# A change to a kernel

A Trainium2 kernel in Tile for eight cores. Each change is traced through the code before it is run; then its result is given, and at the end why.

## The inputs

From the reference program:

~~~python
D_MODEL = 1024
BATCH = 1
SEQ = 1024
DEPTH = 2
N_META = 16
BLOCK = 128
META_PAD = BLOCK - N_META
RMS_EPS = 1e-6
NEG_INF = -1e30
LRU_WIDTH = D_MODEL // 2
LRU_HEADS = 8
LRU_BLOCK_W = LRU_WIDTH // LRU_HEADS
CONV_W = 4
LRU_C = 8.0
ATT_HEADS = 8
ATT_KV_HEADS = 2
ATT_HEAD_DIM = 64
WINDOW = 128
ROPE_THETA = 500000.0
ROT_DIM = ATT_HEAD_DIM // 4
Q_WIDTH = ATT_HEADS * ATT_HEAD_DIM
KV_WIDTH = ATT_KV_HEADS * ATT_HEAD_DIM
AB_IN_WIDTH = 2 * LRU_WIDTH + Q_WIDTH + 2 * KV_WIDTH
AB_OUT_WIDTH = LRU_WIDTH + Q_WIDTH
SPLIT_AB = (LRU_WIDTH, 2 * LRU_WIDTH, 2 * LRU_WIDTH + Q_WIDTH, 2 * LRU_WIDTH + Q_WIDTH + KV_WIDTH)
RET_HEADS = 4
RET_QK_DIM = D_MODEL // RET_HEADS
RET_V_DIM = 2 * D_MODEL // RET_HEADS
RET_THETA = 10000.0
RET_IN_WIDTH = 6 * D_MODEL
SPLIT_RET = (D_MODEL, 2 * D_MODEL, 4 * D_MODEL)
D_FF = -(-8 * D_MODEL // (3 * 256)) * 256
kernel_name = 'hybrid_rglru_swa_retention_block'
F32 = jnp.float32
~~~

The reference program's inputs, by name, type and shape, before any split over the cores:

~~~text
x: bfloat16 [1, 1024, 1024]
meta_tokens: bfloat16 [16, 1024]
mix_norm_ab: bfloat16 [1, 1024]
ab_w_in: bfloat16 [1, 1024, 1792]
lru_conv_w: bfloat16 [1, 4, 512]
lru_conv_b: bfloat16 [1, 512]
lru_w_a: bfloat16 [1, 8, 64, 64]
lru_b_a: bfloat16 [1, 8, 64]
lru_w_i: bfloat16 [1, 8, 64, 64]
lru_b_i: bfloat16 [1, 8, 64]
lru_lambda: bfloat16 [1, 512]
q_norm: bfloat16 [1, 64]
k_norm: bfloat16 [1, 64]
attn_sinks: bfloat16 [1, 8]
ab_w_out: bfloat16 [1, 1024, 1024]
mix_norm_ret: bfloat16 [1, 1024]
ret_w_in: bfloat16 [1, 1024, 6144]
ret_w_out: bfloat16 [1, 2048, 1024]
ffn_norm: bfloat16 [2, 1024]
ffn_w_gu: bfloat16 [2, 1024, 5632]
ffn_w_down: bfloat16 [2, 2816, 1024]
~~~

## The kernel

This version passes the check below. Parts that the changes do not touch are left out, as marked.

~~~python
from contextlib import ExitStack
import numpy as np
import ml_dtypes
import concourse.bass as bass
import concourse.tile as tile
from concourse import mybir
from concourse.kernels.custom_comms.mesh import (
    tile_mesh_allgather_device,
    tile_mesh_alltoall_device,
)
BF = mybir.dt.bfloat16
F32 = mybir.dt.float32
ACT = mybir.ActivationFunctionType
ALU = mybir.AluOpType
AX = mybir.AxisListType
GROUPS = [list(range(8))]
EPS = 1e-6
T = 1040
OWN = 130
NPBF = ml_dtypes.bfloat16
def input_shard_spec():
    return {}
def _tables():
# ... lines 24 to 27 left out
    for b in range(9):
        rows = np.arange(16) if b == 0 else np.arange(128)
        p = rows if b == 0 else 16 + 128 * (b - 1) + rows
        c, s = np.cos(ang[p]), np.sin(ang[p])
        att[rows, b, 0] = np.concatenate([c, c], -1)
        att[rows, b, 1] = np.concatenate([-s, s], -1)
    f_ret = 10000.0 ** (-np.arange(128) / 128.0)
    ang = f_ret[:, None] * np.concatenate([pos[16:], pos[:16]])[None, :]
    tp = np.concatenate([pos[16:], pos[:16]]) - 520.0
    c, s = np.cos(ang), np.sin(ang)
    ret = np.zeros((4, 128, 2, 2, T), np.float64)
    for h in range(4):
        lg = np.log1p(-(2.0 ** (-5.0 - h)))
        dq = np.exp(lg * tp)
        dk = np.exp(-lg * tp) / 16.0
        ret[h, :, 0, 0], ret[h, :, 0, 1] = c * dq, s * dq
        ret[h, :, 1, 0], ret[h, :, 1, 1] = c * dk, s * dk
    j = np.arange(128)
    cst = np.zeros((128, 512), np.float32)
    cst[:, 0:128] = np.eye(128)
    cst[:, 128:256] = np.where(j[None, :] > j[:, None], 0.0, -1e30)
    cst[:, 256:384] = np.where(j[None, :] <= j[:, None], 0.0, -1e30)
    cst[:, 384:512] = j[:, None] <= j[None, :]
    return att, ret.astype(NPBF), cst.astype(NPBF)
def kernel(tc, ins, outs):
    nc = tc.nc
    att_np, ret_np, cst_np = _tables()
    att_d = nc.inline_tensor(att_np, name="att_tab")
    ret_d = nc.inline_tensor(ret_np, name="ret_tab")
    cst_d = nc.inline_tensor(cst_np, name="cst_tab")
    pid = nc.sync.partition_id()
    pg = nc.gpsimd.partition_id()
    pa = nc.scalar.partition_id()
    es = ExitStack()
    with es:
        _body(tc, nc, ins, outs, att_d, ret_d, cst_d, pid, pg, pa, es)
def _body(tc, nc, ins, outs, att_d, ret_d, cst_d, pid, pg, pa, es):
    es.enter_context(nc.allow_non_contiguous_dma(reason="small parameter loads"))
    cp = es.enter_context(tc.sbuf_pool(name="const", bufs=1))
    wp = es.enter_context(tc.sbuf_pool(name="wring", bufs=1))
    ap = es.enter_context(tc.sbuf_pool(name="act", bufs=1))
    ph0 = ExitStack()
    p0 = ph0.enter_context(tc.sbuf_pool(name="ph0", bufs=1, side="right"))
    pp0 = ph0.enter_context(tc.psum_pool(name="psph0", bufs=1))
    x = ins["x"]
    mt = ins["meta_tokens"]
    wi = ins["ab_w_in"]
    cst = cp.tile([128, 512], BF, name="cst")
    nc.sync.dma_start(cst[:], cst_d[:, :])
    ident, mask, caus = cst[:, 0:128], cst[:, 128:384], cst[:, 384:512]
    wab = p0.tile([128, 8, 320], BF, name="wab")
    kv = pa // 4
    def pload(name, src):
        t = cp.tile([128, 8], BF, name=name + "_b")
        nc.scalar.dma_start(t[:], src.rearrange("(k p) -> p k", p=128))
        return t
    def pconv(name, t):
        f = cp.tile([128, 8], F32, name=name)
        nc.vector.tensor_copy(f[:], t[:])
        return f
    g_ab_b = pload("g_ab", ins["mix_norm_ab"][0, :])
    xm = p0.tile([19, 1024], BF, name="xm")
    nc.sync.dma_start(xm[0:16], mt[:, :])
    nc.sync.dma_start(xm[16:19], x[0, 509:512, :])
    ORDER = (1, 5, 2, 6, 3, 7, 4, 8)
    x_sb = {}
    for b in ORDER:
        x_sb[b] = p0.tile([128, 1024], BF, name="x_sb", tag="x_sb", bufs=4)
    def load_x(b):
        nc.sync.dma_start(x_sb[b][:], x[0, (b - 1) * 128:b * 128, :])
    for (o, off) in ((128, pa * 64 + 1024), (192, kv * 64 + 1536), (256, kv * 64 + 1664),
# ... lines 99 to 103 left out
    qkg_b = cp.tile([128, 128], BF, name="qkg_b")
    nc.sync.dma_start(qkg_b[:, 0:64], ins["q_norm"][0, :].partition_broadcast(128))
    nc.sync.dma_start(qkg_b[:, 64:128], ins["k_norm"][0, :].partition_broadcast(128))
    att_t = p0.tile([128, 9, 2, 16], F32, name="att_t")
    nc.sync.dma_start(att_t[:], att_d[:, :, :, :])
    vec_b = cp.tile([128, 9], BF, name="vec_b")
    wbd = cp.tile([128, 2, 128], BF, name="wbd")
# ... lines 111 to 121 left out
    for b in ORDER[2:]:
        load_x(b)
    g_f0_b = pload("g_f0", ins["ffn_norm"][0, :])
    g_rt_b = pload("g_rt", ins["mix_norm_ret"][0, :])
    g_f1_b = pload("g_f1", ins["ffn_norm"][1, :])
    xo = p0.tile([128, 1024], BF, name="xo")
    nc.sync.dma_start(xo[:], x[0, bass.ds(pid * 128, 128), :])
    xom = p0.tile([2, 1024], BF, name="xom")
    nc.sync.dma_start(xom[:], mt[bass.ds(pid * 2, 2), :])
    def wchunk():
        return wp.tile([128, 4096], BF, name="wchunk", tag="w8", bufs=13)
    ab_out = []
    wo = ins["ab_w_out"]
    for c in range(2):
        t = wchunk()
        v = t[:].rearrange("p (r n) -> p r n", r=4)
        nc.sync.dma_start(v[0:64], wo[0, c * 256:(c + 1) * 256, :].rearrange("(r p) n -> p r n", p=64))
        nc.sync.dma_start(v[64:128], wo[0, 512 + c * 256:512 + (c + 1) * 256, :].rearrange("(r p) n -> p r n", p=64))
        ab_out.append(v)
    def load_ffn(l):
        gu, dn = [], []
        src = ins["ffn_w_gu"][l].rearrange("(k p) n -> p k n", p=128)
        for c in range(11):
            t = wchunk()
            v = t[:].rearrange("p (k n) -> p k n", k=8)
            nc.sync.dma_start(v[:, :, 0:256], src[:, :, c * 256:(c + 1) * 256])
            nc.sync.dma_start(v[:, :, 256:512], src[:, :, 2816 + c * 256:2816 + (c + 1) * 256])
            gu.append(v)
        src = ins["ffn_w_down"][l].rearrange("(k p) n -> p k n", p=128)
        for c in range(6):
            t = wchunk()
            n = 4 if c < 5 else 2
            v = t[:].rearrange("p (k n) -> p k n", k=4)
            for i in range(0, n, 2):
                nc.sync.dma_start(v[:, i:i + 2], src[:, c * 4 + i:c * 4 + i + 2, :])
            dn.append(v)
        return gu, dn
    gu0, dn0 = load_ffn(0)
    rw = ins["ret_w_in"][0].rearrange("(k p) n -> p k n", p=128)
    hd = pid // 2
    rot = cp.tile([128, 2, 2, T], BF, name="rot")
    nc.sync.dma_start(rot[:], ret_d[bass.ds(hd, 1), :, :, :, :].rearrange("o p a b t -> p (o a) b t"))
    wqk = wchunk()[:].rearrange("p (k n) -> p k n", k=8)
    nc.sync.dma_start(wqk[:, :, 0:256], rw[:, :, bass.ds(hd * 256, 256)])
    nc.sync.dma_start(wqk[:, :, 256:512], rw[:, :, bass.ds(hd * 256 + 1024, 256)])
    wv = wchunk()[:].rearrange("p (k n) -> p k n", k=8)
    nc.sync.dma_start(wv[:, :, 0:256], rw[:, :, bass.ds(pid * 256 + 2048, 256)])
    wg = []
    for c in range(4):
        v = wchunk()[:].rearrange("p (k n) -> p k n", k=8)
        for i in range(2):
            nc.sync.dma_start(v[:, 4 * i:4 * i + 4], rw[:, 4 * i:4 * i + 4, 4096 + c * 512:4096 + (c + 1) * 512])
        wg.append(v)
    wro = []
    rsrc = ins["ret_w_out"][0].rearrange("(k p) n -> p k n", p=128)
    for c in range(4):
        v = wchunk()[:].rearrange("p (k n) -> p k n", k=4)
        for i in range(0, 4, 2):
            nc.sync.dma_start(v[:, i:i + 2], rsrc[:, c * 4 + i:c * 4 + i + 2, :])
        wro.append(v)
    gu1, dn1 = load_ffn(1)
    g_ab = pconv("g_ab", g_ab_b)
    W = p0.tile([128, 8, 448], BF, name="W")
    for k in range(8):
        nc.vector.tensor_scalar(W[:, k, 128:320], wab[:, k, 128:320], g_ab[:, k:k + 1], None, ALU.mult)
    for k in range(8):
        nc.vector.scalar_tensor_tensor(W[:, k, 320:448], wab[:, k, 128:256], g_ab[:, k:k + 1], W[:, k, 128:256], ALU.mult, ALU.subtract)
    for k in range(8):
        nc.gpsimd.tensor_scalar(W[:, k, 0:128], wab[:, k, 0:128], g_ab[:, k:k + 1], None, ALU.mult)
    qkg = cp.tile([128, 128], F32, name="qkg")
    nc.vector.tensor_copy(qkg[:], qkg_b[:])
    idf = cp.tile([128, 128], F32, name="idf")
    nc.vector.tensor_copy(idf[:], ident)
    ones = cp.tile([128, 128], BF, name="ones")
    nc.vector.memset(ones[:], 1.0)
    mhalf = cp.tile([128, 8], F32, name="mhalf")
    nc.vector.memset(mhalf[:], -0.5)
    eps_t = cp.tile([128, 1], F32, name="eps_t")
    nc.vector.memset(eps_t[:], EPS)
    vec = cp.tile([128, 9], F32, name="vec")
    hb = cp.tile([128, 2], F32, name="hb")
    nsink = cp.tile([128, 1], F32, name="nsink")
    sp = cp.tile([128, 8], F32, name="sp")
    ch = cp.tile([128, 2], F32, name="ch")
    dg = cp.tile([128, 4, 128], BF, name="dg")
    def params():
        nc.vector.tensor_copy(vec[:], vec_b[:])
        nc.vector.tensor_scalar(hb[:], vec[:, 1:3], 0.5, None, ALU.mult)
# ... lines 210 to 226 left out
    NL = 528
    y = ap.tile([128, 8, OWN], BF, name="y")
    hT = ap.tile([128, 8, OWN], F32, name="hT")
    xr = p0.tile([128, 3 + NL], BF, name="xr")
    nc.gpsimd.memset(xr[:, 0:19], 0.0)
    gb = p0.tile([128, NL], F32, name="gb", tag="gbhs")
    v_sb = p0.tile([128, 9, 64], BF, name="v_sb")
    qT = p0.tile([64, T], F32, name="qT")
    kT = p0.tile([64, T], F32, name="kT")
    xT = p0.tile([128, 9, 8, 128], BF, name="xT")
    xc = p0.tile([128, NL], BF, name="xc")
    th_a = p0.tile([128, NL], F32, name="th_a")
    th_i = p0.tile([128, NL], BF, name="th_i")
    a_t = p0.tile([128, NL], F32, name="a_t")
    m_t = p0.tile([128, NL], F32, name="m_t")
    gel = p0.tile([128, NL], BF, name="gel")
    def pst(shape, dt=F32, tag="pt", bufs=2):
        return pp0.tile(shape, dt, name="psb", tag=tag, bufs=bufs)
    def project(blocks, P):
        nb = len(blocks)
        b0 = blocks[0][0]
        qk = p0.tile([128, 2, 2, 64], F32, name="qk", tag="qk", bufs=2)
        st = p0.tile([128, 2, 2], F32, name="st", tag="st%d" % b0)
        for bi, (b, src) in enumerate(blocks):
            junk = p0.tile([128, 1024], BF, name="junk", tag="junk", bufs=1)
# ... lines 252 to 265 left out
        Q = P if b0 else 16
        n2 = nb * 2
        qf = qk[0:Q, 0:nb].rearrange("p b a d -> p (b a) d")
        sq = p0.tile([128, 4, 64], F32, name="sq", tag="sq", bufs=2)
        qr = p0.tile([128, 4], F32, name="qr", tag="qr", bufs=2)
# ... lines 271 to 276 left out
        r2 = p0.tile([128, 2, 2, 16], F32, name="r2", tag="r2", bufs=2)
        qv = qk[0:Q, 0:nb]
        bstep = 1 if nb == 1 else blocks[1][0] - b0
        def tab(i, lo, hi):
            t = att_t[0:Q, b0:b0 + (nb - 1) * bstep + 1:bstep, i, lo:hi]
            return t.unsqueeze(2).to_broadcast([Q, nb, 2, hi - lo])
# ... lines 283 to 299 left out
        for bi, (b, src) in enumerate(blocks):
# ... lines 301 to 303 left out
        rb = p0.tile([128, 2, 128], F32, name="rb", tag="rb", bufs=2)
# ... lines 305 to 315 left out
    def scores(blocks):
        nb = len(blocks)
        meta = blocks[0] == 0
        P = 16 if meta else 128
        asm = p0.tile([128, 5, 2], F32, name="asm", tag="asm", bufs=3)
        p_t = p0.tile([128, 2, 272], BF, name="p_t", tag="p_t", bufs=2)
        S, Ws = [], []
        for i, b in enumerate(blocks):
# ... lines 324 to 326 left out
            if meta:
                W_ = 16
                nc.tensor.matmul(sps[0:16, 0:16], ident[0:16, 0:16], mask[0:16, 128:144], start=True, stop=False, skip_group_check=True)
                nc.tensor.matmul(sps[0:16, 0:16], qT[:, 0:16], kT[:, 0:16], start=False, stop=True, skip_group_check=True)
            else:
                m0 = 128 if b == 1 else 0
                k0 = q0 if b == 1 else q0 - 128
                W_ = 16 + 256 - m0
# ... lines 335 to 342 left out
        A = asm[0:P, :, 0:nb]
# ... lines 344 to 349 left out
    def values(state):
        blocks, Ws, p_t = state
        nb = len(blocks)
        meta = blocks[0] == 0
        P = 16 if meta else 128
        pT = p0.tile([128, 2, 2, 128], BF, name="pT", tag="pT", bufs=2)
        pTm = p0.tile([16, 2, 128], BF, name="pTm", tag="pTm", bufs=2)
# ... lines 357 to 380 left out
    def lru(c0, c1):
        n = c1 - c0
        pt = pst([128, 512])
# ... lines 384 to 396 left out
        w0 = p0.tile([128, 272], F32, name="w0", tag="w0", bufs=1)
        for (p_, d0) in (((0, 64), c0), ((64, 128), max(c0, 16))):
# ... lines 399 to 405 left out
            nc.gpsimd.tensor_tensor(gel[sl, d0:c1], u_, g_, ALU.mult)
    def xblk(b):
        return (b, x_sb[b][:])
    project([(0, xm[:, :])], 19)
    params()
    project([xblk(1), xblk(5)], 128)
    s0 = scores([0])
# ... lines 413 to 428 left out
    hs = p0.tile([128, NL], F32, name="hs", tag="gbhs")
# ... lines 430 to 432 left out
    h0e = p0.tile([128, 1], F32, name="h0e")
# ... lines 434 to 446 left out
    for k in range(8):
        nc.tensor.transpose(tp[:, k, 0:2], xom[:, k * 128:(k + 1) * 128], ident[0:2, 0:2])
    nc.vector.tensor_copy(hT[:, :, 128:130], tp[:, :, 0:2])
    yall = ap.tile([128, 8, OWN], BF, name="yall")
    tile_mesh_alltoall_device(tc, yall[:], y[:], replica_groups=GROUPS)
    ph0.close()
    p1 = es.enter_context(tc.sbuf_pool(name="ph1", bufs=1, side="right", reuse_waits="tile"))
    pp = es.enter_context(tc.psum_pool(name="psph1", bufs=1))
    def ps(shape, dt=F32, tag="ps", bufs=7):
        return pp.tile(shape, dt, name="psb", tag=tag, bufs=bufs)
    g_f0, g_rt, g_f1 = pconv("g_f0", g_f0_b), pconv("g_rt", g_rt_b), pconv("g_f1", g_f1_b)
    sqt = p1.tile([128, 8, OWN], BF, name="sqt")
    def residual(d, pt, n, scale, gain, hg):
        if scale is not None:
            tmp = p1.tile([128, OWN], F32, name="rtmp", tag="rtmp", bufs=2)
            nc.vector.tensor_tensor(tmp[:, 0:n], pt, scale[:, 0:n], ALU.mult)
            nc.vector.tensor_tensor(hT[:, d, 0:n], hT[:, d, 0:n], tmp[:, 0:n], ALU.add)
        else:
            nc.vector.tensor_tensor(hT[:, d, 0:n], hT[:, d, 0:n], pt, ALU.add)
        nc.scalar.mul(hg[:, d, 0:n], hT[:, d, 0:n], gain[:, d:d + 1])
        nc.scalar.activation(sqt[:, d, 0:n], hT[:, d, 0:n], ACT.Square)
    def rstd(n, name):
        pt = ps([128, 512])
        for k in range(8):
            nc.tensor.matmul(pt[:, 0:n], ones[:], sqt[:, k, 0:n], start=(k == 0), stop=(k == 7))
        rs = p1.tile([128, OWN], F32, name=name)
        nc.scalar.activation(rs[:, 0:n], pt[:, 0:n], ACT.Sqrt, scale=1.0 / 1024, bias=eps_t[:])
        nc.vector.reciprocal(rs[:, 0:n], rs[:, 0:n])
        return rs
    def hidden(hg, rsf, gu, n):
        hid = p1.tile([128, 22, OWN], BF, name="hid", tag="hid", bufs=1)
        rs = None
        for c in range(11):
            pgt, put = ps([128, 2, 256]), ps([128, 2, 256])
            for (dst, o) in ((pgt, 0), (put, 256)):
                for i in range(2):
                    for k in range(8):
                        nc.tensor.matmul(dst[:, i, 0:n], gu[c][:, k, o + i * 128:o + (i + 1) * 128], hg[:, k, 0:n], start=(k == 0), stop=(k == 7))
            if rs is None:
                rs = rsf()
            gs = p1.tile([128, 2, OWN], F32, name="gs", tag="gsr", bufs=2)
            nc.vector.tensor_tensor(gs[:, :, 0:n], pgt[:, :, 0:n], rs[:, 0:n].unsqueeze(1).to_broadcast([128, 2, n]), ALU.mult)
            sg = p1.tile([128, 2, OWN], BF, name="sg", tag="sg", bufs=2)
            nc.scalar.activation(sg[:, :, 0:n], gs[:, :, 0:n], ACT.Silu)
            nc.vector.tensor_tensor(hid[:, 2 * c:2 * c + 2, 0:n], sg[:, :, 0:n], put[:, :, 0:n], ALU.mult)
        return hid, rs
    hg0 = p1.tile([128, 8, OWN], BF, name="hg0", tag="hg0")
    for d in range(8):
        pt = ps([128, 512])
        for r in range(8):
            nc.tensor.matmul(pt[:, 0:OWN], ab_out[r // 4][:, r % 4, d * 128:(d + 1) * 128], yall[:, r, :], start=(r == 0), stop=(r == 7))
        residual(d, pt[:, 0:OWN], OWN, None, g_f0, hg0)
    hid, rs0 = hidden(hg0, lambda: rstd(OWN, "rs0"), gu0, OWN)
    hgr = p1.tile([128, 8, OWN], BF, name="hgr")
    hall = [p1.tile([128, 8, 2, OWN], BF, name="hall%d" % i, tag="big%d" % i) for i in range(4)]
    for d in range(8):
        pt = ps([128, 512])
        for k in range(22):
            nc.tensor.matmul(pt[:, 0:OWN], dn0[k // 4][:, k % 4, d * 128:(d + 1) * 128], hid[:, k, :], start=(k == 0), stop=(k == 21))
        residual(d, pt[:, 0:OWN], OWN, rs0, g_rt, hgr)
        if d % 2 == 1:
            tile_mesh_allgather_device(tc, hall[d // 2][:].rearrange("p r k t -> p r (k t)"),
                                       hgr[:, d - 1:d + 1, :].rearrange("p k t -> p (k t)"),
                                       "R p f -> S p R f", replica_groups=GROUPS)
    rsr = rstd(OWN, "rsr")
    rall = p1.tile([128, 8, OWN], F32, name="rall", tag="tA")
    tile_mesh_allgather_device(tc, rall[:], rsr[:], "R p f -> S p R f", replica_groups=GROUPS)
    hm = p1.tile([128, 8, 16], BF, name="hm")
    for i in range(4):
        nc.vector.tensor_copy(hm[:, 2 * i:2 * i + 2].rearrange("p k (r t) -> p r k t", t=2), hall[i][:, :, :, 128:130])
    sgT = p1.tile([128, 16, 128], BF, name="sgT")
    def gate(c):
        pt = ps([128, 4, 128])
        for i in range(4):
            for k in range(8):
                nc.tensor.matmul(pt[:, i, :], wg[c][:, k, i * 128:(i + 1) * 128], hgr[:, k, 0:128], start=(k == 0), stop=(k == 7))
        gs = p1.tile([128, 4, 128], F32, name="gsr", tag="gsr", bufs=2)
        nc.vector.tensor_tensor(gs[:], pt[:], rsr[:, 0:128].unsqueeze(1).to_broadcast([128, 4, 128]), ALU.mult)
        nc.scalar.activation(sgT[:, c * 4:c * 4 + 4, :], gs[:], ACT.Silu)
    gate(0)
    gate(1)
    rx = rall[:, :, 0:128]
    rm = rall[:, :, 128:130]
    r2x = p1.tile([128, 8, OWN], F32, name="r2x", tag="tB")
    nc.vector.tensor_tensor(r2x[:], rall[:], rall[:], ALU.mult)
    for a in range(2):
        src = rall if a == 0 else r2x
        for i in range(2):
            nc.vector.tensor_tensor(rot[:, a, i, 0:1024].rearrange("p (r t) -> p r t", r=8), rot[:, a, i, 0:1024].rearrange("p (r t) -> p r t", r=8), src[:, :, 0:128], ALU.mult)
            nc.vector.tensor_tensor(rot[:, a, i, 1024:T].rearrange("p (r t) -> p r t", r=8), rot[:, a, i, 1024:T].rearrange("p (r t) -> p r t", r=8), src[:, :, 128:130], ALU.mult)
    qkr = p1.tile([128, 2, 2, T], BF, name="qkr")
    for (s0, ns, d0, n) in ((0, 8, 1024, 16), (0, 4, 0, 512), (4, 4, 512, 512)):
        for a in range(2):
            raw = p1.tile([128, 2, 512], BF, name="raw", tag="raw", bufs=2)
            for hh in range(2):
                pt = ps([128, 512])
                for k in range(8):
                    nc.tensor.matmul(pt[:, 0:n], wqk[:, k, a * 256 + hh * 128:a * 256 + (hh + 1) * 128],
                                     hm[:, k, :] if n == 16 else hall[k // 2][:, s0:s0 + ns, k % 2, 0:128], start=(k == 0), stop=(k == 7))
                nc.scalar.copy(raw[:, hh, 0:n], pt[:, 0:n])
            u = p1.tile([128, 2, 512], BF, name="u", tag="u", bufs=2)
            cs, sn = rot[:, a, 0, d0:d0 + n], rot[:, a, 1, d0:d0 + n]
            q1, q2 = raw[:, 0, 0:n], raw[:, 1, 0:n]
            nc.vector.tensor_tensor(u[:, 0, 0:n], q2, sn, ALU.mult)
            nc.vector.tensor_tensor(u[:, 1, 0:n], q1, sn, ALU.mult)
            nc.vector.tensor_tensor(q1, q1, cs, ALU.mult)
            nc.vector.tensor_tensor(q2, q2, cs, ALU.mult)
            nc.vector.tensor_tensor(qkr[:, a, 0, d0:d0 + n], q1, u[:, 0, 0:n], ALU.subtract)
            nc.vector.tensor_tensor(qkr[:, a, 1, d0:d0 + n], q2, u[:, 1, 0:n], ALU.add)
    vr = p1.tile([128, 9, 256], BF, name="vr", tag="tC")
    kt = p1.tile([128, 9, 2, 128], BF, name="kt", tag="tD")
    for c in range(9):
        P = 16 if c == 0 else 128
        d0 = 1024 if c == 0 else (c - 1) * 128
        pt = ps([128, 512])
        for k in range(8):
            lh = hm[:, k, :] if c == 0 else hall[k // 2][:, c - 1, k % 2, 0:128]
            nc.tensor.matmul(pt[0:P, 0:256], lh, wv[:, k, 0:256], start=(k == 0), stop=(k == 7))
        nc.scalar.copy(vr[0:P, c, :], pt[0:P, 0:256])
        tk = ps([128, 2, 128], BF)
        for hh in range(2):
            nc.tensor.transpose(tk[0:P, hh, :], qkr[:, 1, hh, d0:d0 + P], ident)
        nc.scalar.copy(kt[0:P, c], tk[0:P])
    ot = p1.tile([128, 8, 2, 128], BF, name="ot", tag="tB")
    stp = pp.tile([128, 2, 256], F32, name="stp", tag="st", bufs=1)
    for c in range(9):
        P = 16 if c == 0 else 128
        d0 = 1024 if c == 0 else (c - 1) * 128
        if c > 0:
            stb = p1.tile([128, 2, 256], BF, name="stb", tag="stb", bufs=2)
            nc.scalar.copy(stb[:], stp[:])
            sp_ = ps([128, 512])
            for hh in range(2):
                nc.tensor.matmul(sp_[:, 0:128], qkr[:, 1, hh, d0:d0 + 128], qkr[:, 0, hh, d0:d0 + 128], start=(hh == 0), stop=(hh == 1))
            sT = p1.tile([128, 128], BF, name="sT", tag="sT", bufs=2)
# ... lines 582 to 592 left out
    oall = p1.tile([128, 8, 2, 128], BF, name="oall", tag="tA")
# ... lines 594 to 596 left out
    so = p1.tile([128, 16, 128], BF, name="so", tag="tC")
    og = p1.tile([128, 16, 128], BF, name="og", tag="tD")
# ... lines 599 to 601 left out
    pt = ps([128, 4, 128])
# ... lines 603 to 605 left out
    rh = p1.tile([128, 4, 128], F32, name="rh")
    nc.scalar.activation(rh[:], pt[:], ACT.Sqrt, scale=1.0 / 512, bias=eps_t[:])
    nc.vector.reciprocal(rh[:], rh[:])
    rb = p1.tile([128, 4, 128], BF, name="rb")
    nc.vector.tensor_copy(rb[:], rh[:])
    for h in range(4):
        nc.vector.tensor_tensor(og[:, 4 * h:4 * h + 4, :], og[:, 4 * h:4 * h + 4, :], rb[:, h, :].unsqueeze(1).to_broadcast([128, 4, 128]), ALU.mult)
    hg1 = p1.tile([128, 8, OWN], BF, name="hg1", tag="hg0")
    for d in range(8):
        pt = ps([128, 512])
        for k in range(16):
            nc.tensor.matmul(pt[:, 0:128], wro[k // 4][:, k % 4, d * 128:(d + 1) * 128], og[:, k, :], start=(k == 0), stop=(k == 15))
        residual(d, pt[:, 0:128], 128, None, g_f1, hg1)
    hid, rs1 = hidden(hg1, lambda: rstd(128, "rs1"), gu1, 128)
    rtok = p1.tile([128, 1], F32, name="rtok")
    pt = ps([128, 512])
    for k in range(8):
        nc.tensor.matmul(pt[:, 0:1], sqt[:, k, 0:128], ones[:, 0:1], start=(k == 0), stop=(k == 7))
    nc.vector.tensor_scalar(rtok[:], pt[:, 0:1], 1.0 / 1024, EPS, ALU.mult, ALU.add)
    nc.gpsimd.tensor_tensor(rtok[:], rtok[:], mhalf[:, 0:1], ALU.pow)
    htok = p1.tile([128, 1024], F32, name="htok", tag="tB")
    for q in range(2):
        pt = ps([128, 512])
        for i in range(4):
            nc.tensor.transpose(pt[:, i * 128:(i + 1) * 128], hT[:, q * 4 + i, 0:128], idf[:])
        nc.scalar.copy(htok[:, q * 512:(q + 1) * 512], pt[:])
    res = p1.tile([128, 1024], BF, name="res")
    NQ = 4
    w = 1024 // NQ
    for q in range(NQ):
        pt = ps([128, 512])
        for k in range(22):
            nc.tensor.matmul(pt[:, 0:w], hid[:, k, 0:128], dn1[k // 4][:, k % 4, q * w:(q + 1) * w], start=(k == 0), stop=(k == 21))
        nc.vector.scalar_tensor_tensor(res[:, q * w:(q + 1) * w], pt[:, 0:w], rtok[:], htok[:, q * w:(q + 1) * w], ALU.mult, ALU.add)
        ro = p1.tile([128, 8, w], BF, name="ro%d" % q, tag="big%d" % q)
        tile_mesh_allgather_device(tc, ro[:], res[:, q * w:(q + 1) * w], "R p f -> S p R f", replica_groups=GROUPS)
        nc.sync.dma_start(outs[0][0, :, q * w:(q + 1) * w].rearrange("(r p) n -> p r n", p=128), ro[:])
~~~

## The check

Each version is built for the chip and then run in the instruction-level simulator with its race detector on. The run must end, and the outputs must be finite and agree with the reference within bounds. A version can fail by a data race, a semaphore race, a deadlock, NaN or inf, wrong values, a read of memory that it has not written, or a refusal by the build. The simulator fills memory that was never written with NaN and refuses most reads of bytes that still belong to an earlier tile. Tile gives a tile its slot at its first write; tiles of one tag take their slots in the order in which the code first writes them, while other ready work may be reordered; a deadlock over slots is found when the kernel is built.

## Change 1, to the kernel above

~~~diff
--- before.py
+++ after.py
@@ -7,6 +7,13 @@
 from concourse.kernels.custom_comms.mesh import (
     tile_mesh_allgather_device,
     tile_mesh_alltoall_device,
+)
+from concourse.kernels.custom_comms.operand import DstId, remote_transfer
+from concourse.libnrt import (
+    TRN2_NUM_CORES_PER_NODE as NODE,
+    PhysicalAddress,
+    get_dma_mask_from_physical,
+    logical_to_physical_core_id,
 )
 BF = mybir.dt.bfloat16
 F32 = mybir.dt.float32
@@ -35,13 +42,13 @@
     ang = f_ret[:, None] * np.concatenate([pos[16:], pos[:16]])[None, :]
     tp = np.concatenate([pos[16:], pos[:16]]) - 520.0
     c, s = np.cos(ang), np.sin(ang)
-    ret = np.zeros((4, 128, 2, 2, T), np.float64)
+    ret = np.zeros((8, 128, 2, T), np.float64)
     for h in range(4):
         lg = np.log1p(-(2.0 ** (-5.0 - h)))
         dq = np.exp(lg * tp)
         dk = np.exp(-lg * tp) / 16.0
-        ret[h, :, 0, 0], ret[h, :, 0, 1] = c * dq, s * dq
-        ret[h, :, 1, 0], ret[h, :, 1, 1] = c * dk, s * dk
+        ret[2 * h, :, 0], ret[2 * h, :, 1] = c * dq, s * dq
+        ret[2 * h + 1, :, 0], ret[2 * h + 1, :, 1] = c * dk, s * dk
     j = np.arange(128)
     cst = np.zeros((128, 512), np.float32)
     cst[:, 0:128] = np.eye(128)
@@ -61,6 +68,37 @@
     es = ExitStack()
     with es:
         _body(tc, nc, ins, outs, att_d, ret_d, cst_d, pid, pg, pa, es)
+def _peers(n_sends, logical, phys_of, ranks):
+    me = phys_of[logical]
+    out, taken, per = [], 0, 16 // n_sends
+    for r in ranks:
+        dst = phys_of[logical - logical % 8 + r]
+        free = get_dma_mask_from_physical(me, dst) & ~taken
+        mask = sum(1 << e for e in [e for e in range(16) if free >> e & 1][:per])
+        assert bin(mask).count("1") == per
+        taken |= mask
+        out.append((dst, mask))
+    return out
+def _pair_send(tc, out, in_, slots=None):
+    table = {}
+    for parity in (0, 1):
+        phys_of = [logical_to_physical_core_id(l, parity, trn_type="TRN2") for l in range(NODE)]
+        for l in range(NODE):
+            ranks = [(l % 8) ^ 1] + ([l % 8] if slots else [])
+            table[parity, phys_of[l]] = (l % 2, _peers(len(ranks), l, phys_of, ranks))
+    alike = all(table[0, p] == table[1, p] for p in range(NODE))
+    n_eng = 16
+    with tc.collective(replica_groups=GROUPS, shared_outs=[out], sems=1, alternate_barrier_sems=True) as cc:
+        for arm in tc.SwitchCoreId([mybir.EngineType.Pool], n=NODE if alike else 4 * NODE):
+            par, sends = table[arm.node_id_4 & 1, arm.pa.phys]
+            dst = slots(par) if slots else out
+            transfers = []
+            for phys, mask in sends:
+                pa = PhysicalAddress.from_phys(phys)
+                transfers.append(remote_transfer(dst_ids=[DstId(rid=pa.rid, pnc=pa.pnc)], dma_engine_mask=mask,
+                                                 remote_sem=cc.sems[0].sem, src=in_, dst=dst))
+            cc.remote_dma_fused(transfers)
+        cc.wait_inc(cc.sems[0], 8 * 2 if slots else n_eng, acquire=[out])
 def _body(tc, nc, ins, outs, att_d, ret_d, cst_d, pid, pg, pa, es):
     es.enter_context(nc.allow_non_contiguous_dma(reason="small parameter loads"))
     cp = es.enter_context(tc.sbuf_pool(name="const", bufs=1))
@@ -128,58 +166,80 @@
     nc.sync.dma_start(xo[:], x[0, bass.ds(pid * 128, 128), :])
     xom = p0.tile([2, 1024], BF, name="xom")
     nc.sync.dma_start(xom[:], mt[bass.ds(pid * 2, 2), :])
-    def wchunk():
-        return wp.tile([128, 4096], BF, name="wchunk", tag="w8", bufs=13)
-    ab_out = []
+    f = pid % 2
+    hd = pid // 2
+    RING = 13
+    loads = []
+    def chunk(fill):
+        box = []
+        def go():
+            t = wp.tile([128, 4096], BF, name="wchunk", tag="w8", bufs=RING)
+            box.append(fill(t))
+        loads.append(go)
+        return box
+    def pump(n=1):
+        for _ in range(n):
+            if loads:
+                loads.pop(0)()
     wo = ins["ab_w_out"]
-    for c in range(2):
-        t = wchunk()
-        v = t[:].rearrange("p (r n) -> p r n", r=4)
-        nc.sync.dma_start(v[0:64], wo[0, c * 256:(c + 1) * 256, :].rearrange("(r p) n -> p r n", p=64))
-        nc.sync.dma_start(v[64:128], wo[0, 512 + c * 256:512 + (c + 1) * 256, :].rearrange("(r p) n -> p r n", p=64))
-        ab_out.append(v)
-    def load_ffn(l):
-        gu, dn = [], []
-        src = ins["ffn_w_gu"][l].rearrange("(k p) n -> p k n", p=128)
-        for c in range(11):
-            t = wchunk()
-            v = t[:].rearrange("p (k n) -> p k n", k=8)
-            nc.sync.dma_start(v[:, :, 0:256], src[:, :, c * 256:(c + 1) * 256])
-            nc.sync.dma_start(v[:, :, 256:512], src[:, :, 2816 + c * 256:2816 + (c + 1) * 256])
-            gu.append(v)
-        src = ins["ffn_w_down"][l].rearrange("(k p) n -> p k n", p=128)
-        for c in range(6):
-            t = wchunk()
-            n = 4 if c < 5 else 2
+    def f_out(c):
+        def fill(t):
+            v = t[:].rearrange("p (r n) -> p r n", r=4)
+            nc.sync.dma_start(v[0:64], wo[0, c * 256:(c + 1) * 256, :].rearrange("(r p) n -> p r n", p=64))
+            nc.sync.dma_start(v[64:128], wo[0, 512 + c * 256:512 + (c + 1) * 256, :].rearrange("(r p) n -> p r n", p=64))
+            return v
+        return fill
+    def f_gu(l, c):
+        def fill(t):
+            n = 256 if c < 5 else 128
+            v = t[:, 0:16 * n].rearrange("p (k n) -> p k n", k=8)
+            src = ins["ffn_w_gu"][l].rearrange("(k p) n -> p k n", p=128)
+            for i in range(2):
+                nc.sync.dma_start(v[:, :, i * n:(i + 1) * n], src[:, :, bass.ds(f * 1408 + (i * 2816 + c * 256), n)])
+            return v
+        return fill
+    def f_dn(l, c):
+        def fill(t):
+            n = 4 if c < 2 else 3
             v = t[:].rearrange("p (k n) -> p k n", k=4)
             for i in range(0, n, 2):
-                nc.sync.dma_start(v[:, i:i + 2], src[:, c * 4 + i:c * 4 + i + 2, :])
-            dn.append(v)
-        return gu, dn
-    gu0, dn0 = load_ffn(0)
+                m = min(2, n - i)
+                nc.sync.dma_start(v[:, i:i + m], ins["ffn_w_down"][l, bass.ds(f * 1408 + (c * 4 + i) * 128, m * 128), :].rearrange("(k p) n -> p k n", p=128))
+            return v
+        return fill
     rw = ins["ret_w_in"][0].rearrange("(k p) n -> p k n", p=128)
-    hd = pid // 2
-    rot = cp.tile([128, 2, 2, T], BF, name="rot")
-    nc.sync.dma_start(rot[:], ret_d[bass.ds(hd, 1), :, :, :, :].rearrange("o p a b t -> p (o a) b t"))
-    wqk = wchunk()[:].rearrange("p (k n) -> p k n", k=8)
-    nc.sync.dma_start(wqk[:, :, 0:256], rw[:, :, bass.ds(hd * 256, 256)])
-    nc.sync.dma_start(wqk[:, :, 256:512], rw[:, :, bass.ds(hd * 256 + 1024, 256)])
-    wv = wchunk()[:].rearrange("p (k n) -> p k n", k=8)
-    nc.sync.dma_start(wv[:, :, 0:256], rw[:, :, bass.ds(pid * 256 + 2048, 256)])
-    wg = []
-    for c in range(4):
-        v = wchunk()[:].rearrange("p (k n) -> p k n", k=8)
-        for i in range(2):
-            nc.sync.dma_start(v[:, 4 * i:4 * i + 4], rw[:, 4 * i:4 * i + 4, 4096 + c * 512:4096 + (c + 1) * 512])
-        wg.append(v)
-    wro = []
+    def f_qkv(t):
+        v = t[:].rearrange("p (k n) -> p k n", k=8)
+        nc.sync.dma_start(v[:, :, 0:256], rw[:, :, bass.ds(hd * 256 + f * 1024, 256)])
+        nc.sync.dma_start(v[:, :, 256:512], rw[:, :, bass.ds(pid * 256 + 2048, 256)])
+        return v
+    def f_g(c):
+        def fill(t):
+            v = t[:].rearrange("p (k n) -> p k n", k=8)
+            for i in range(2):
+                nc.sync.dma_start(v[:, 4 * i:4 * i + 4], rw[:, 4 * i:4 * i + 4, 4096 + c * 512:4096 + (c + 1) * 512])
+            return v
+        return fill
     rsrc = ins["ret_w_out"][0].rearrange("(k p) n -> p k n", p=128)
-    for c in range(4):
-        v = wchunk()[:].rearrange("p (k n) -> p k n", k=4)
-        for i in range(0, 4, 2):
-            nc.sync.dma_start(v[:, i:i + 2], rsrc[:, c * 4 + i:c * 4 + i + 2, :])
-        wro.append(v)
-    gu1, dn1 = load_ffn(1)
+    def f_ro(c):
+        def fill(t):
+            v = t[:].rearrange("p (k n) -> p k n", k=4)
+            for i in range(0, 4, 2):
+                nc.sync.dma_start(v[:, i:i + 2], rsrc[:, c * 4 + i:c * 4 + i + 2, :])
+            return v
+        return fill
+    ab_out = [chunk(f_out(c)) for c in range(2)]
+    gu0 = [chunk(f_gu(0, c)) for c in range(6)]
+    dn0 = [chunk(f_dn(0, c)) for c in range(3)]
+    wg01 = [chunk(f_g(c)) for c in range(2)]
+    wqkv = chunk(f_qkv)
+    wg = wg01 + [chunk(f_g(c)) for c in range(2, 4)]
+    wro = [chunk(f_ro(c)) for c in range(4)]
+    gu1 = [chunk(f_gu(1, c)) for c in range(6)]
+    dn1 = [chunk(f_dn(1, c)) for c in range(3)]
+    rot = cp.tile([128, 2, T], BF, name="rot")
+    pump(RING)
+    nc.sync.dma_start(rot[:], ret_d[bass.ds(pid, 1), :, :, :].rearrange("o p b t -> p (o b) t"))
     g_ab = pconv("g_ab", g_ab_b)
     W = p0.tile([128, 8, 448], BF, name="W")
     for k in range(8):
@@ -473,36 +533,64 @@
         nc.scalar.activation(rs[:, 0:n], pt[:, 0:n], ACT.Sqrt, scale=1.0 / 1024, bias=eps_t[:])
         nc.vector.reciprocal(rs[:, 0:n], rs[:, 0:n])
         return rs
-    def hidden(hg, rsf, gu, n):
-        hid = p1.tile([128, 22, OWN], BF, name="hid", tag="hid", bufs=1)
+    def swiglu_up(hg, hn, rsf, send, gu, n):
+        hid = p1.tile([128, 2, 11, OWN], BF, name="hid", tag="hid", bufs=1)
         rs = None
-        for c in range(11):
-            pgt, put = ps([128, 2, 256]), ps([128, 2, 256])
-            for (dst, o) in ((pgt, 0), (put, 256)):
-                for i in range(2):
-                    for k in range(8):
-                        nc.tensor.matmul(dst[:, i, 0:n], gu[c][:, k, o + i * 128:o + (i + 1) * 128], hg[:, k, 0:n], start=(k == 0), stop=(k == 7))
-            if rs is None:
-                rs = rsf()
-            gs = p1.tile([128, 2, OWN], F32, name="gs", tag="gsr", bufs=2)
-            nc.vector.tensor_tensor(gs[:, :, 0:n], pgt[:, :, 0:n], rs[:, 0:n].unsqueeze(1).to_broadcast([128, 2, n]), ALU.mult)
-            sg = p1.tile([128, 2, OWN], BF, name="sg", tag="sg", bufs=2)
-            nc.scalar.activation(sg[:, :, 0:n], gs[:, :, 0:n], ACT.Silu)
-            nc.vector.tensor_tensor(hid[:, 2 * c:2 * c + 2, 0:n], sg[:, :, 0:n], put[:, :, 0:n], ALU.mult)
+        for s in range(2):
+            src = hg if s == 0 else hn
+            for c in range(6):
+                nb = 2 if c < 5 else 1
+                w = gu[c][0]
+                pgt, put = ps([128, 2, 256]), ps([128, 2, 256])
+                for (dst, o) in ((pgt, 0), (put, nb * 128)):
+                    for i in range(nb):
+                        for k in range(8):
+                            nc.tensor.matmul(dst[:, i, 0:n], w[:, k, o + i * 128:o + (i + 1) * 128], src[:, k, 0:n], start=(k == 0), stop=(k == 7))
+                if rs is None:
+                    rs = rsf()
+                    send(rs)
+                sg = p1.tile([128, 2, OWN], BF, name="sg", tag="sg", bufs=2)
+                if s == 0:
+                    gs = p1.tile([128, 2, OWN], F32, name="gs", tag="gsr", bufs=2)
+                    nc.vector.tensor_tensor(gs[:, 0:nb, 0:n], pgt[:, 0:nb, 0:n], rs[:, 0:n].unsqueeze(1).to_broadcast([128, nb, n]), ALU.mult)
+                    nc.scalar.activation(sg[:, 0:nb, 0:n], gs[:, 0:nb, 0:n], ACT.Silu)
+                else:
+                    nc.scalar.activation(sg[:, 0:nb, 0:n], pgt[:, 0:nb, 0:n], ACT.Silu)
+                    pump()
+                nc.vector.tensor_tensor(hid[:, s, 2 * c:2 * c + nb, 0:n], sg[:, 0:nb, 0:n], put[:, 0:nb, 0:n], ALU.mult)
         return hid, rs
+    def sender(gain, hnr, n):
+        def send(rs):
+            hns = p1.tile([128, 8, OWN], BF, name="hns", tag="hns")
+            for d in range(8):
+                nc.vector.scalar_tensor_tensor(hns[:, d, 0:n], hT[:, d, 0:n], gain[:, d:d + 1], rs[:, 0:n], ALU.mult, ALU.mult)
+            _pair_send(tc, hnr[:], hns[:])
+        return send
     hg0 = p1.tile([128, 8, OWN], BF, name="hg0", tag="hg0")
     for d in range(8):
         pt = ps([128, 512])
         for r in range(8):
-            nc.tensor.matmul(pt[:, 0:OWN], ab_out[r // 4][:, r % 4, d * 128:(d + 1) * 128], yall[:, r, :], start=(r == 0), stop=(r == 7))
+            nc.tensor.matmul(pt[:, 0:OWN], ab_out[r // 4][0][:, r % 4, d * 128:(d + 1) * 128], yall[:, r, :], start=(r == 0), stop=(r == 7))
         residual(d, pt[:, 0:OWN], OWN, None, g_f0, hg0)
-    hid, rs0 = hidden(hg0, lambda: rstd(OWN, "rs0"), gu0, OWN)
+    pump(2)
+    hnr = p1.tile([128, 8, OWN], BF, name="hnr", tag="hnr")
+    hid, rs0 = swiglu_up(hg0, hnr, lambda: rstd(OWN, "rs0"), sender(g_f0, hnr, OWN), gu0, OWN)
+    snd = p1.tile([128, 8, OWN], F32, name="snd", tag="snd")
+    rcv = p1.tile([128, 8, OWN], F32, name="rcv", tag="tC")
+    for d in range(8):
+        pt = ps([128, 512])
+        for k in range(11):
+            nc.tensor.matmul(pt[:, 0:OWN], dn0[k // 4][0][:, k % 4, d * 128:(d + 1) * 128], hid[:, 1, k, :], start=(k == 0), stop=(k == 10))
+        nc.scalar.copy(snd[:, d, :], pt[:, 0:OWN])
+        if d % 4 == 3:
+            _pair_send(tc, rcv[:, d - 3:d + 1, :], snd[:, d - 3:d + 1, :])
     hgr = p1.tile([128, 8, OWN], BF, name="hgr")
     hall = [p1.tile([128, 8, 2, OWN], BF, name="hall%d" % i, tag="big%d" % i) for i in range(4)]
     for d in range(8):
         pt = ps([128, 512])
-        for k in range(22):
-            nc.tensor.matmul(pt[:, 0:OWN], dn0[k // 4][:, k % 4, d * 128:(d + 1) * 128], hid[:, k, :], start=(k == 0), stop=(k == 21))
+        for k in range(11):
+            nc.tensor.matmul(pt[:, 0:OWN], dn0[k // 4][0][:, k % 4, d * 128:(d + 1) * 128], hid[:, 0, k, :], start=(k == 0), stop=(k == 10))
+        nc.vector.tensor_tensor(hT[:, d, :], hT[:, d, :], rcv[:, d, :], ALU.add)
         residual(d, pt[:, 0:OWN], OWN, rs0, g_rt, hgr)
         if d % 2 == 1:
             tile_mesh_allgather_device(tc, hall[d // 2][:].rearrange("p r k t -> p r (k t)"),
@@ -511,6 +599,7 @@
     rsr = rstd(OWN, "rsr")
     rall = p1.tile([128, 8, OWN], F32, name="rall", tag="tA")
     tile_mesh_allgather_device(tc, rall[:], rsr[:], "R p f -> S p R f", replica_groups=GROUPS)
+    pump(3)
     hm = p1.tile([128, 8, 16], BF, name="hm")
     for i in range(4):
         nc.vector.tensor_copy(hm[:, 2 * i:2 * i + 2].rearrange("p k (r t) -> p r k t", t=2), hall[i][:, :, :, 128:130])
@@ -519,54 +608,64 @@
         pt = ps([128, 4, 128])
         for i in range(4):
             for k in range(8):
-                nc.tensor.matmul(pt[:, i, :], wg[c][:, k, i * 128:(i + 1) * 128], hgr[:, k, 0:128], start=(k == 0), stop=(k == 7))
+                nc.tensor.matmul(pt[:, i, :], wg[c][0][:, k, i * 128:(i + 1) * 128], hgr[:, k, 0:128], start=(k == 0), stop=(k == 7))
         gs = p1.tile([128, 4, 128], F32, name="gsr", tag="gsr", bufs=2)
         nc.vector.tensor_tensor(gs[:], pt[:], rsr[:, 0:128].unsqueeze(1).to_broadcast([128, 4, 128]), ALU.mult)
         nc.scalar.activation(sgT[:, c * 4:c * 4 + 4, :], gs[:], ACT.Silu)
+        pump()
     gate(0)
     gate(1)
-    rx = rall[:, :, 0:128]
-    rm = rall[:, :, 128:130]
-    r2x = p1.tile([128, 8, OWN], F32, name="r2x", tag="tB")
-    nc.vector.tensor_tensor(r2x[:], rall[:], rall[:], ALU.mult)
-    for a in range(2):
-        src = rall if a == 0 else r2x
-        for i in range(2):
-            nc.vector.tensor_tensor(rot[:, a, i, 0:1024].rearrange("p (r t) -> p r t", r=8), rot[:, a, i, 0:1024].rearrange("p (r t) -> p r t", r=8), src[:, :, 0:128], ALU.mult)
-            nc.vector.tensor_tensor(rot[:, a, i, 1024:T].rearrange("p (r t) -> p r t", r=8), rot[:, a, i, 1024:T].rearrange("p (r t) -> p r t", r=8), src[:, :, 128:130], ALU.mult)
+    rm = p1.tile([128, 16], F32, name="rm")
+    nc.vector.tensor_copy(rm[:].rearrange("p (r t) -> p r t", t=2), rall[:, :, 128:130])
+    for i in range(2):
+        nc.vector.tensor_tensor(rot[:, i, 0:1024].rearrange("p (r t) -> p r t", r=8), rot[:, i, 0:1024].rearrange("p (r t) -> p r t", r=8), rall[:, :, 0:128], ALU.mult)
+        nc.vector.tensor_tensor(rot[:, i, 1024:T], rot[:, i, 1024:T], rm[:], ALU.mult)
+    prt = ps([128, 512])
+    nc.tensor.matmul(prt[0:16, 0:1], rm[0:1, :], idf[0:1, 0:1], start=True, stop=True)
+    for s in range(8):
+        nc.tensor.matmul(prt[:, 1 + s:2 + s], rall[0:1, s, 0:128], idf[0:1, 0:1], start=True, stop=True)
+    rt = p1.tile([128, 9], F32, name="rt")
+    nc.vector.tensor_copy(rt[:, 1:9], prt[:, 1:9])
+    nc.vector.tensor_copy(rt[0:16, 0:1], prt[0:16, 0:1])
+    qkm = p1.tile([128, 2, T], BF, name="qkm", tag="snd")
     qkr = p1.tile([128, 2, 2, T], BF, name="qkr")
+    wqk = wqkv[0]
     for (s0, ns, d0, n) in ((0, 8, 1024, 16), (0, 4, 0, 512), (4, 4, 512, 512)):
-        for a in range(2):
-            raw = p1.tile([128, 2, 512], BF, name="raw", tag="raw", bufs=2)
-            for hh in range(2):
-                pt = ps([128, 512])
-                for k in range(8):
-                    nc.tensor.matmul(pt[:, 0:n], wqk[:, k, a * 256 + hh * 128:a * 256 + (hh + 1) * 128],
-                                     hm[:, k, :] if n == 16 else hall[k // 2][:, s0:s0 + ns, k % 2, 0:128], start=(k == 0), stop=(k == 7))
-                nc.scalar.copy(raw[:, hh, 0:n], pt[:, 0:n])
-            u = p1.tile([128, 2, 512], BF, name="u", tag="u", bufs=2)
-            cs, sn = rot[:, a, 0, d0:d0 + n], rot[:, a, 1, d0:d0 + n]
-            q1, q2 = raw[:, 0, 0:n], raw[:, 1, 0:n]
-            nc.vector.tensor_tensor(u[:, 0, 0:n], q2, sn, ALU.mult)
-            nc.vector.tensor_tensor(u[:, 1, 0:n], q1, sn, ALU.mult)
-            nc.vector.tensor_tensor(q1, q1, cs, ALU.mult)
-            nc.vector.tensor_tensor(q2, q2, cs, ALU.mult)
-            nc.vector.tensor_tensor(qkr[:, a, 0, d0:d0 + n], q1, u[:, 0, 0:n], ALU.subtract)
-            nc.vector.tensor_tensor(qkr[:, a, 1, d0:d0 + n], q2, u[:, 1, 0:n], ALU.add)
+        raw = p1.tile([128, 2, 512], BF, name="raw", tag="raw", bufs=2)
+        for hh in range(2):
+            pt = ps([128, 512])
+            for k in range(8):
+                nc.tensor.matmul(pt[:, 0:n], wqk[:, k, hh * 128:(hh + 1) * 128],
+                                 hm[:, k, :] if n == 16 else hall[k // 2][:, s0:s0 + ns, k % 2, 0:128], start=(k == 0), stop=(k == 7))
+            nc.scalar.copy(raw[:, hh, 0:n], pt[:, 0:n])
+        u = p1.tile([128, 2, 512], BF, name="u", tag="u", bufs=1)
+        cs, sn = rot[:, 0, d0:d0 + n], rot[:, 1, d0:d0 + n]
+        q1, q2 = raw[:, 0, 0:n], raw[:, 1, 0:n]
+        nc.vector.tensor_tensor(u[:, 0, 0:n], q2, sn, ALU.mult)
+        nc.vector.tensor_tensor(u[:, 1, 0:n], q1, sn, ALU.mult)
+        nc.vector.tensor_tensor(q1, q1, cs, ALU.mult)
+        nc.vector.tensor_tensor(q2, q2, cs, ALU.mult)
+        nc.vector.tensor_tensor(qkm[:, 0, d0:d0 + n], q1, u[:, 0, 0:n], ALU.subtract)
+        nc.vector.tensor_tensor(qkm[:, 1, d0:d0 + n], q2, u[:, 1, 0:n], ALU.add)
+    _pair_send(tc, qkr[:].rearrange("p a b t -> p (a b t)"), qkm[:].rearrange("p b t -> p (b t)"),
+               slots=lambda par: qkr[:, par].rearrange("p b t -> p (b t)"))
     vr = p1.tile([128, 9, 256], BF, name="vr", tag="tC")
-    kt = p1.tile([128, 9, 2, 128], BF, name="kt", tag="tD")
     for c in range(9):
         P = 16 if c == 0 else 128
-        d0 = 1024 if c == 0 else (c - 1) * 128
         pt = ps([128, 512])
         for k in range(8):
             lh = hm[:, k, :] if c == 0 else hall[k // 2][:, c - 1, k % 2, 0:128]
-            nc.tensor.matmul(pt[0:P, 0:256], lh, wv[:, k, 0:256], start=(k == 0), stop=(k == 7))
-        nc.scalar.copy(vr[0:P, c, :], pt[0:P, 0:256])
+            nc.tensor.matmul(pt[0:P, 0:256], lh, wqk[:, k, 256:512], start=(k == 0), stop=(k == 7))
+        nc.scalar.mul(vr[0:P, c, :], pt[0:P, 0:256], rt[0:P, c:c + 1])
+    pump()
+    kt = p1.tile([128, 9, 2, 128], BF, name="kt", tag="tD")
+    for c in range(8):
+        P = 16 if c == 0 else 128
+        d0 = 1024 if c == 0 else (c - 1) * 128
         tk = ps([128, 2, 128], BF)
         for hh in range(2):
             nc.tensor.transpose(tk[0:P, hh, :], qkr[:, 1, hh, d0:d0 + P], ident)
-        nc.scalar.copy(kt[0:P, c], tk[0:P])
+        nc.vector.tensor_copy(kt[0:P, c], tk[0:P])
     ot = p1.tile([128, 8, 2, 128], BF, name="ot", tag="tB")
     stp = pp.tile([128, 2, 256], F32, name="stp", tag="st", bufs=1)
     for c in range(9):
@@ -614,9 +713,11 @@
     for d in range(8):
         pt = ps([128, 512])
         for k in range(16):
-            nc.tensor.matmul(pt[:, 0:128], wro[k // 4][:, k % 4, d * 128:(d + 1) * 128], og[:, k, :], start=(k == 0), stop=(k == 15))
+            nc.tensor.matmul(pt[:, 0:128], wro[k // 4][0][:, k % 4, d * 128:(d + 1) * 128], og[:, k, :], start=(k == 0), stop=(k == 15))
         residual(d, pt[:, 0:128], 128, None, g_f1, hg1)
-    hid, rs1 = hidden(hg1, lambda: rstd(128, "rs1"), gu1, 128)
+    pump(4)
+    hnr = p1.tile([128, 8, OWN], BF, name="hnr", tag="hnr")
+    hid, rs1 = swiglu_up(hg1, hnr, lambda: rstd(128, "rs1"), sender(g_f1, hnr, 128), gu1, 128)
     rtok = p1.tile([128, 1], F32, name="rtok")
     pt = ps([128, 512])
     for k in range(8):
@@ -629,13 +730,22 @@
         for i in range(4):
             nc.tensor.transpose(pt[:, i * 128:(i + 1) * 128], hT[:, q * 4 + i, 0:128], idf[:])
         nc.scalar.copy(htok[:, q * 512:(q + 1) * 512], pt[:])
+    snd = p1.tile([128, 1024], F32, name="snd1", tag="snd")
+    rcv = p1.tile([128, 1024], F32, name="rcv1", tag="tC")
+    for q in range(2):
+        pt = ps([128, 512])
+        for k in range(11):
+            nc.tensor.matmul(pt[:], hid[:, 1, k, 0:128], dn1[k // 4][0][:, k % 4, q * 512:(q + 1) * 512], start=(k == 0), stop=(k == 10))
+        nc.scalar.copy(snd[:, q * 512:(q + 1) * 512], pt[:])
+        _pair_send(tc, rcv[:, q * 512:(q + 1) * 512], snd[:, q * 512:(q + 1) * 512])
     res = p1.tile([128, 1024], BF, name="res")
     NQ = 4
     w = 1024 // NQ
     for q in range(NQ):
         pt = ps([128, 512])
-        for k in range(22):
-            nc.tensor.matmul(pt[:, 0:w], hid[:, k, 0:128], dn1[k // 4][:, k % 4, q * w:(q + 1) * w], start=(k == 0), stop=(k == 21))
+        for k in range(11):
+            nc.tensor.matmul(pt[:, 0:w], hid[:, 0, k, 0:128], dn1[k // 4][0][:, k % 4, q * w:(q + 1) * w], start=(k == 0), stop=(k == 10))
+        nc.vector.tensor_tensor(htok[:, q * w:(q + 1) * w], htok[:, q * w:(q + 1) * w], rcv[:, q * w:(q + 1) * w], ALU.add)
         nc.vector.scalar_tensor_tensor(res[:, q * w:(q + 1) * w], pt[:, 0:w], rtok[:], htok[:, q * w:(q + 1) * w], ALU.mult, ALU.add)
         ro = p1.tile([128, 8, w], BF, name="ro%d" % q, tag="big%d" % q)
         tile_mesh_allgather_device(tc, ro[:], res[:, q * w:(q + 1) * w], "R p f -> S p R f", replica_groups=GROUPS)
~~~

### Trace

**Step 1. Hunks in order.**
- Imports: remote-transfer helpers.
- `_tables`: `ret` goes from (4,128,2,2,T) to (8,128,2,T), with q at `2*h` and k at `2*h+1`.
- `_peers`, `_pair_send`: new collective, one semaphore, waits for 16.
- Weight loads: deferred through `chunk`/`pump`, tag "w8", 13 slots. FFN weights are halved by `f`, q or k is chosen by `f`, and `rot` is [128,2,T].
- `swiglu_up`, `sender`: `hid` [128,2,11,OWN]; new tags "hns", "hnr".
- First FFN down: `snd` (tag "snd"), `rcv` (tag "tC"), pair sends of four d at a time.
- Retention: `rm`, `prt`, `rt`, `qkm` (tag "snd"), `qkr` filled remotely, `u` with one buffer, `kt` loop of 8.
- Output projection: index `[0]`, `pump(4)`, second `swiglu_up` with n = 128.
- Final: `snd1`, `rcv1`, K loop of 11, `htok` plus `rcv`.

**Step 2. Does the ring deadlock or lose a chunk?** The queue is ab_out 0–1, gu0 2–7, dn0 8–10, wg0–1 11–12, wqkv 13, wg2–3 14–15, wro 16–19, gu1 20–25, dn1 26–28. `pump(RING)` issues 0–12.
- After the ab_out matmuls, `pump(2)` issues 13 and 14 into the slots of 0 and 1.
- In `s == 1`, trip c issues 15+c into the slot of gu0[c]: c = 0 gives 15 over 2, c = 5 gives 20 over 7. Each follows that chunk's last matmuls.
- `pump(3)` issues 21–23 over dn0. Gates 0 and 1 issue 24 and 25 over wg0 and wg1.
- The pump after the V loop issues 26 over wqkv. 27 and 28 come from the later gates, whose calls are not printed, or at the latest from `pump(4)`.

Every box is filled before its `[0]` in the printed code, and every overwritten chunk has had its readers written first. The ring closes.

**Step 3. Weight shapes.** 1408 = 11·128. `f_gu` with c = 5 takes n = 128, columns 1280–1407 of each half; the row is 2n wide, and the reader's offset `nb * 128` equals n. `f_dn` gives 4+4+3 = 11 row blocks, with `m = 1` on the last trip. `hd * 256 + f * 1024` selects q for even cores and k for odd, matching row `pid` = 2h+f of `ret`. These agree.

**Step 4. Is the FFN split right numerically?** Slot s = 0 keeps the old rule: gate times rs, and up scaled later by `rs0` or `rtok`. Slot s = 1 uses `hns` = hT·gain·rs from the partner, so its product already carries both factors. Its partial sum comes back in `rcv` and is added unscaled to `hT` or `htok`. The sum is complete in both FFNs.

**Step 5. Semaphore counts.** A single send requires 16 mask bits by the `assert`, so 16 engines serve the transfer. The two-destination form uses 8 engines per send, and each core receives 8 from itself and 8 from its partner: `8 * 2` = 16. The Trainium skill's DMA page says that only the full count means that all data has landed; both waits ask for the full count. Whether the mask helper offers enough engines, and how the collective alternates its barriers, lies in library code not printed; no fault follows from the visible lines.

**Step 6. qkr.** The even core sends q into `qkr[:, 0]` and the odd core k into `qkr[:, 1]`, each to itself and its partner. `acquire=[out]` covers both slots. `qkm` is written over 1024–1039, 0–511 and 512–1023, so the whole of T. Readers have all bytes.

**Step 7. Row scale.** `rm[0:1, :]` as stationary [1,16] against [1,1] yields 16 rows in column 0; each `rall[0:1, s, 0:128]` yields 128 rows in column 1+s. Columns are disjoint. A later `start=True` clears bits but not data, as the Trainium skill's PSUM page states, so earlier columns survive. The old square of rall on k becomes rall on k and `rt` on v. Equivalent.

**Step 8. kt.** `for c in range(8)` leaves `kt[:, 8]` unwritten. The state update that reads `kt` is left out; chunk 8's state would have no later reader among nine chunks. It stays undecided.

**Step 9. Space.** Added: hns 2080, hnr 2080, snd 4160, and about 130 for `rm`/`rt`. Removed: 4160 from `rot`, 2048 from `u`, 64 from tB. `hid` is unchanged at 5720. Growth is about 2.2 KB per partition. The total cannot be formed because tiles are left out, so no refusal is shown.

**Step 10. Does every send read only written bytes?** `snd`, `qkm` and `snd1` are written whole before or slice by slice with their sends. For `hns` the lines are:
`hns = p1.tile([128, 8, OWN], BF, name="hns", tag="hns")`
`nc.vector.scalar_tensor_tensor(hns[:, d, 0:n], ...)`
`_pair_send(tc, hnr[:], hns[:])`

First call, n = 130: d = 0, 4 and 7 each write columns 0–129, so all 1040 elements are written. Second call, `sender(g_f1, hnr, 128)`: d = 0 writes elements 0–127, d = 4 writes 520–647, d = 7 writes 910–1037. Elements 128–129, 648–649 and 1038–1039, and the like for every d, receive no write.

The source of the transfer is still the full `hns[:]`. The tag has one buffer, so the second tile sits in the first one's slot, and those 16 elements per partition still hold the first FFN's `hns`.

**Step 11. Could anything close it?** No memset touches `hns`, and no other line writes it. The consumer `src[:, k, 0:n]` never uses the two columns, so values would not suffer; the read by the DMA happens regardless. The check refuses most reads of bytes that still belong to an earlier tile. `hnr` itself is received in full, so the fault is at the source.

**Step 12. Forecast.** The second pair send of normalised activations should be refused on every core and every schedule. The unseen reader of `kt[:, 8]` would be the same kind of fault earlier, but is not shown. The library's masks and barriers and the tight space remain lesser risks. The expected first failure is a read of another tile's leftover bytes.

Verdict before the run: it reads memory that it has not written, or goes out of bounds (chance of passing: 9 in 100).

### Result

The version read memory that it had not written, or went out of bounds.

~~~text
concourse.bass_interp.WorkerFailure: Worker process crashed during simulation: 1 (exit code 1), 2 (exit code 1), 3 (exit code 1), 4 (exit code 1), 5 (exit code 1), 6 (exit code 1), 7 (exit code 1), 8 (exit code 1)
Worker 1 raised RuntimeError: Attempt to read data for sbuf tensor hns_3294 (id: 235) accessed memory that's potentially conflicting with
- hns_1262 (line 564, id: 141)
~~~

## Trying a fix

Step 10 found this. `hns_3294` is the second FFN's `hns`; `hns_1262`, with line 564 and id 141, is the first one's in that slot. The repair must make source and destination exactly `n` wide; sizing both tiles so keeps the transfer contiguous and sends no filler.

~~~diff
--- before.py
+++ after.py
@@ -562,5 +562,5 @@
     def sender(gain, hnr, n):
         def send(rs):
-            hns = p1.tile([128, 8, OWN], BF, name="hns", tag="hns")
+            hns = p1.tile([128, 8, n], BF, name="hns", tag="hns")
             for d in range(8):
                 nc.vector.scalar_tensor_tensor(hns[:, d, 0:n], hT[:, d, 0:n], gain[:, d:d + 1], rs[:, 0:n], ALU.mult, ALU.mult)
@@ -717,5 +717,5 @@
         residual(d, pt[:, 0:128], 128, None, g_f1, hg1)
     pump(4)
-    hnr = p1.tile([128, 8, OWN], BF, name="hnr", tag="hnr")
+    hnr = p1.tile([128, 8, 128], BF, name="hnr", tag="hnr")
     hid, rs1 = swiglu_up(hg1, hnr, lambda: rstd(128, "rs1"), sender(g_f1, hnr, 128), gu1, 128)
     rtok = p1.tile([128, 1], F32, name="rtok")
~~~

With n = 128 both tiles hold 1024 elements per partition, and the eight writes cover the whole source. The tags keep their size from the 1040-element tiles, so space does not grow. Readers use only `0:n`. The `kt[:, 8]` worry recedes, since retention precedes this send by data. What remains is the last pair sends with `snd1` and `rcv1`, and numerical or race faults not yet reached. Chance of passing: 81 in 100.

The patched version passed the check.

The run bears out that the source `hns`, wider than what was written to it, was the fault behind the refusal; `hnr` was narrowed only to match it. No run was made on a chip. The patch cures it: source and destination now hold 1024 elements, so the second send carries no leftovers. It adds no order and gives up no part of the change. "must make source and destination exactly `n` wide" is too strong, since writing the 16 remaining elements before the send would also do.

## Why change 1 failed

The rule comes from the check's text: most reads of bytes that still belong to an earlier tile are refused, the send's here too, although nobody uses what was read. Before the change there was no `hns` and no pair send. The second FFN's matmuls read `hg[:, k, 0:n]`, so the columns beyond n = 128 were never touched.

A chip would not be harmed by this: the stale values are finite leftovers, and the receiver uses only `src[:, k, 0:n]`, so no output depends on them.

The trace in hindsight. The forecast was right, and by the real cause: step 10 decided it, and step 11 named the refusal. The growth in step 9 stands when recounted: `rot` goes from 8320 to 4160 bytes, `u` from 4096 to 2048, tB from 8·130·4 = 4160 to 4096, so 8320 + about 130 less 6272 is about 2.2 KB. The pass of the patched version settles the open doubt of step 8: its `kt` loop still stops at 8, and no read of `kt[:, 8]` was refused. The doubts over the library in step 5 and over the space in step 9 did not show as failures either.

To carry over. Whenever a tile is written only in part, compare the extent written, here `0:n`, with the extent that each reader takes, a send included, here `hns[:]`. The rest was never written or belongs to an earlier tile, whatever the number of buffers.
